# A change to a kernel

A Trainium2 kernel in raw Bass. Each change is traced through the code before it is run; then its result is given, and at the end why.

## The inputs

From the reference program:

~~~python
D_MODEL = 1024
BATCH = 1
SEQ = 512
DEPTH = 2
HEAD_DIM = 64
N_HEADS = D_MODEL // HEAD_DIM
N_KV_HEADS = 4
GRID_W = 64
NA_ROWS_MAX = 8
NA_COLS = 16
WINDOW = 128
BLOCK = 128
N_BUCKETS = 32
MAX_EXACT = 8
MAX_DISTANCE = 128
D_FF = 4 * D_MODEL
N_MIXERS = 2
N_A_LAYERS = (DEPTH + 1) // 2
N_B_LAYERS = DEPTH // 2
EPS = 1e-6
kernel_name = "hybrid_natten_swa_sqrelu_encoder"
_drawn_inputs = setup_inputs
def setup_inputs(seed: int = 0) -> dict:
    key = jax.random.key(seed)
    ks = jax.random.split(key, 14)
    f32 = jnp.float32
    D = D_MODEL
    kvd = N_KV_HEADS * HEAD_DIM
    res_scale = (2 * DEPTH) ** -0.5
    return {
        "x": jax.random.normal(ks[0], (BATCH, SEQ, D), f32),
        "mix_norm": 1.0 + 0.01 * jax.random.normal(ks[1], (DEPTH, D), f32),
        "mlp_norm": 1.0 + 0.01 * jax.random.normal(ks[2], (DEPTH, D), f32),
        "final_norm": 1.0 + 0.01 * jax.random.normal(ks[3], (D,), f32),
        "na_w_qkv": jax.random.normal(ks[4], (N_A_LAYERS, D, 3 * D), f32) * D ** -0.5,
        "na_rpb": 0.1 * jax.random.normal(ks[5], (N_A_LAYERS, N_HEADS, 2 * NA_ROWS_MAX - 1, 2 * NA_COLS - 1), f32),
        "na_w_o": jax.random.normal(ks[6], (N_A_LAYERS, D, D), f32) * D ** -0.5 * res_scale,
        "swa_w_qkv": jax.random.normal(ks[7], (N_B_LAYERS, D, D + 2 * kvd), f32) * D ** -0.5,
        "swa_sinks": 0.5 * jax.random.normal(ks[8], (N_B_LAYERS, N_HEADS), f32),
        "swa_w_o": jax.random.normal(ks[9], (N_B_LAYERS, D, D), f32) * D ** -0.5 * res_scale,
        "t5_rel_table": 0.1 * jax.random.normal(ks[10], (N_BUCKETS, N_HEADS), f32),
        "mlp_w_in": jax.random.normal(ks[11], (DEPTH, D, D_FF), f32) * D ** -0.5,
        "mlp_w_out": jax.random.normal(ks[12], (DEPTH, D_FF, D), f32) * D_FF ** -0.5 * res_scale,
    }
def setup_inputs(seed=0):
    import zlib
    import numpy as np
    out = dict(_drawn_inputs(seed))
    spreads = {}
    factors = {'mix_norm': 8.0,
     'mlp_norm': 6.749,
     'final_norm': 36.432,
     'na_rpb': 7.66,
     'swa_sinks': 8.0,
     't5_rel_table': 33.43}
    for name, (base, spread) in spreads.items():
        noise = np.random.default_rng([zlib.crc32(name.encode()), seed]).standard_normal(out[name].shape)
        drawn = base * np.exp(spread * noise) if base else spread * noise
        out[name] = __import__('jax').numpy.asarray(drawn.astype(out[name].dtype))
    for name, factor in factors.items():
        out[name] = (out[name] * factor).astype(out[name].dtype)
    return out
~~~

## The kernel

This version passes the check below. Parts that the changes do not touch are left out, as marked.

~~~python
import numpy as np
from contextlib import ExitStack
import concourse.bass as bass
from concourse import mybir
F32 = mybir.dt.float32
F32R = mybir.dt.float32r
ALU = mybir.AluOpType
ACT = mybir.ActivationFunctionType
P = 128
D, SEQ, FF = 1024, 512, 4096
HD, HEADS, KV = 64, 16, 4
TURN = 32
ROWS, COLS = 8, 64
NA_COLS = 16
KT = D // P
PAIRS = HEADS // 2
QT = SEQ // P
BLOCKS = 8
CHUNK = BLOCKS * P
# ... lines 20 to 27 left out
RPB_R, RPB_C = 2 * ROWS - 1, 2 * NA_COLS - 1
PITCH = 64
BIAS_RUN = (ROWS - 1) * PITCH + BIASC
SW_FIRST = [0, 4, 1, 2, 3, 5]
SW_BLOCKS = [(0, 2), (0, 3), (1, 3), (2, 2)]
# ... lines 33 to 37 left out
CH_SW, CH_SWO, CH_MLP1 = 96, 108, 116
CHUNKS = 180
GR_NA, GR_NAO, GR_MLP0, GR_SW, GR_SWO, GR_MLP1 = 0, 24, 32, 80, 92, 100
EARLY = 4
EARLY_BLOCKS = ([(g, k) for g in (0, 1) for k in range(4)]
                + [(g, k) for g in (0, 1) for k in (4, 5)] + [(0, 6), (1, 6), (2, 0), (3, 0)]
# ... lines 44 to 49 stand in the diff
TI_NA, TI_MLP0, TI_SW, TI_MLP1 = 0, 16, 48, 58
NORMS = 5
class At:
    def __init__(self, a, b=0, i=None):
        self.a, self.b, self.i = a, b, i
    def __add__(self, n):
        return At(self.a + n, self.b, self.i)
    def __mul__(self, n):
        return At(self.a * n, self.b * n, self.i)
    @property
    def v(self):
        return self.a if self.i is None or self.b == 0 else self.i * self.b + self.a
    @property
    def half(self):
        return At(self.a // 2, self.b // 2, self.i)
    @property
    def odd(self):
        return self.a % 2
def encoder(nc, xT, wstream, gains, rpb, sinks, rel_table, na_mask, onehot, out):
    t5_dram = nc.dram_tensor("t5_shifted", (QC, HEADS, T5_W), F32, kind="Internal").ap()
    rden_dram = nc.dram_tensor("inverse_sums", (2, TURN, P), F32, kind="Internal").ap()
    rpb_dram = nc.dram_tensor("rpb_reversed", (HEADS, RPB_R * PITCH), F32, kind="Internal").ap()
    with ExitStack() as ctx:
        def sb(name, shape, dt=F32):
            return ctx.enter_context(nc.sbuf_tensor(name, shape, dt))
        def sem(name):
            return ctx.enter_context(nc.semaphore(name))
        x = sb("x_res", [P, KT, SEQ])
        h_hi, h_lo = sb("h_hi", [P, KT, SEQ], F32R), sb("h_lo", [P, KT, SEQ], F32R)
        w_raw = sb("w_raw", [P, 2, CHUNK])
        w_hi, w_lo = sb("w_hi", [P, 2, CHUNK], F32R), sb("w_lo", [P, 2, CHUNK], F32R)
# ... lines 81 to 92 left out
        rpb_pad, rpb_in = sb("rpb_pad", [HEADS, RPB_R, PITCH]), sb("rpb_in", [HEADS, RPB_R, RPB_C])
# ... lines 94 to 96 left out
        scaled = sb("scaled", [P, 2, SEQ])
# ... lines 98 to 102 left out
        eps, one = sb("eps", [P, 1]), sb("one", [P, 1])
        sink, nsink = sb("sink", [P, HEADS]), sb("nsink", [P, HEADS])
        table = sb("table", [32, HEADS])
# ... lines 106 to 108 left out
        t5_row = vT[0:HEADS, :]
        last_std = sb("last_std", [P, 2, 2])
        sw_sink, sw_nsink = sb("sw_sink", [P, 2, 2]), sb("sw_nsink", [P, 2, 2])
        acc = [ctx.enter_context(nc.psum_tensor(f"acc{n}", [P, SEQ], F32)) for n in range(2)]
# ... lines 113 to 116 left out
        w_landed = [sem("w_landed0"), sem("w_landed1")]
        x_landed = [sem(f"x_landed{k}") for k in range(KT)]
        gain_landed, consts_landed, table_landed = sem("gain_landed"), sem("consts_landed"), sem("table_landed")
        rpb_landed, rpb_stored, t5_stored = sem("rpb_landed"), sem("rpb_stored"), sem("t5_stored")
        na_bias_landed = [sem("na_bias_landed0"), sem("na_bias_landed1")]
        t5_bias_landed = [sem("t5_bias_landed0"), sem("t5_bias_landed1")]
        y_stored, sinks_placed, rpb_reversed = sem("y_stored"), sem("sinks_placed"), sem("rpb_reversed")
        filled, pool_filled, ident_made = sem("filled"), sem("pool_filled"), sem("ident_made")
        t5_product, t5_cleared, t5_made = sem("t5_product"), sem("t5_cleared"), sem("t5_made")
        nsink_made = sem("nsink_made")
        w_hi_made, w_split, w_used = sem("w_hi_made"), sem("w_split"), sem("w_used")
        acc_taken = sem("acc_taken")
        early_done = sem("early_done")
        squared, tile_hi, tile_split = sem("squared"), sem("tile_hi"), sem("tile_split")
        x_prepared, h_split, sq_cleared = sem("x_prepared"), sem("h_split"), sem("sq_cleared")
        keys_doubled = sem("keys_doubled")
        idle_made, h_low, first_hi = sem("idle_made"), sem("h_low"), sem("first_hi")
        first_rstd_done, first_rstd_made = sem("first_rstd_done"), sem("first_rstd_made")
        stat_done, std_made, rstd_made = sem("stat_done"), sem("std_made"), sem("rstd_made")
        bias_made, logits_begun = sem("bias_made"), sem("logits_begun")
# ... lines 137 to 142 stand in the diff
        den_made, exp_made, na_first_logits = sem("den_made"), sem("exp_made"), sem("na_first_logits")
        o_shifted = sem("o_shifted")
        first_logits, first_queries_hi = sem("first_logits"), sem("first_queries_hi")
        o_hi_made, o_split = sem("o_hi_made"), sem("o_split")
        y_made = sem("y_made")
        last_rstd_done = sem("last_rstd_done")
# ... lines 149 to 154 left out
        def f32(ap):
            return ap.bitcast(F32)
# ... lines 157 to 168 left out
        def rpb_rows(heads, r):
            first = rpb_dram[heads, 1 + PITCH * r:]
            return bass.AP(first.tensor, first.offset, [[1, QC], [RPB_R * PITCH, 2], [1, BIAS_RUN]])
# ... lines 172 to 176 left out
        TOP, BOTTOM = slice(0, HD), slice(HD, P)
        na_probs = probs[:, 0:QT * ROWS * WC].rearrange("p (j n) -> p j n", j=QT)
        HEAD_ROWS = (TOP, BOTTOM)
        def q_stack(odd, hh):
            return (u_lo if hh else u_hi)[:, 8 + odd, :]
# ... lines 182 to 202 left out
        def sw_pt_part(t, n):
            first, blocks = SW_BLOCKS[n]
            first -= n // 2
            return sw_pt[:, t, first:first + blocks, :, n % 2, :].rearrange("p b h q -> p (b h) q")
        def sw_unit_by(p, n, by):
            return p + (n + by) // 4, (n + by) % 4
# ... lines 209 to 214 left out
        def _(sp):
            def load_weights(c, place=None):
                if c.a >= 2 or c.b:
                    sp.wait_ge(w_split, (c + -1).v)
                sp.dma_start(w_raw[:, c.odd, :], wstream[c.v if place is None else place]).then_inc(w_landed[c.odd], 16)
            def turn_inverse(p, g):
                sp.wait_ge(inv_turned, (p * 2 + (g + 1)).v)
                if p.a >= 1:
                    sp.wait_ge(o_summed, (p * 2 + (HEADS - 1 + g)).v)
# ... lines 224 to 265 left out
        def _(pool):
# ... lines 267 to 273 left out
            first = PITCH - NA_COLS - RPB_C
            nc.gpsimd.tensor_copy(rpb_pad[:, :, first:first + RPB_C], rpb_in[:, ::-1, ::-1]).then_inc(rpb_reversed, 1)
            pool.wait_ge(rpb_reversed, 1)
            pool.dma_start(rpb_dram, rpb_pad[:].rearrange("h r u -> h (r u)")).then_inc(rpb_stored, 16)
            def load_na_bias(pair):
                heads = bass.ds((pair * 2).v, 2)
                if pair.a >= 2 or pair.b:
                    pool.wait_ge(bias_made, (pair * 2 + -2).v)
                for r in range(ROWS):
                    pool.dma_start(bias[QC * r:QC * (r + 1), pair.odd, :, ROWS * PITCH - BIAS_RUN:],
                                   rpb_rows(heads, r)).then_inc(na_bias_landed[pair.odd], 16)
            def masked_bias(pair, g):
                if g == 0:
                    pool.wait_ge(na_bias_landed[pair.odd], ((pair.half + 1) * (16 * ROWS)).v)
                if pair.a >= 1 or pair.b:
                    pool.wait_ge(logits_made, (pair * 2 + (g - 1)).v)
                for i in range(4):
                    rows, j = bias_rows(pair.odd, i // 2), 2 * g + i % 2
# ... lines 292 to 295 left out
            def split_weights(c):
                pool.wait_ge(w_hi_made, c + 1)
                pool.wait_ge(w_split, c)
                nc.gpsimd.tensor_tensor(w_lo[:, c % 2, :], w_raw[:, c % 2, :], f32(w_hi[:, c % 2, :]),
                                        ALU.subtract).then_inc(w_split, 1)
            def load_t5_bias(pair):
                heads = bass.ds((pair * 2).v, 2)
                for a in range(P // QC):
# ... lines 304 to 309 stand in the diff
                nc.gpsimd.tensor_copy(sw_nsink[:, pair.odd, :], nsink[:, heads]).then_inc(sinks_placed, 1)
            pool.wait_ge(rpb_stored, 16)
            load_na_bias(At(0))
            pool.dma_start(sink[:], sinks.partition_broadcast(P)).then_inc(consts_landed, 16)
# ... lines 314 to 320 left out
            with pool.Fori(0, PAIRS // 2 - 1) as i:
                for n in range(1, 3):
                    pair = At(n, 2, i)
                    masked_bias(pair, 0)
                    load_na_bias(pair + 1)
                    masked_bias(pair, 1)
# ... lines 327 to 331 left out
            pool.wait_ge(bias_made, HEADS)
            pool.wait_ge(t5_stored, 16 * QC)
            pool.wait_ge(nsink_made, 1)
            for pair in range(2):
                load_t5_bias(At(pair))
                place_sinks(At(pair))
            split_weights(CH_MLP0 + 2)
            for kv in range(2):
                pool.wait_ge(tile_split, TI_SW + 2 * kv + 1)
                for hh in range(2):
# ... lines 342 to 347 stand in the diff
                    pool.wait_ge(probs_made, (pair * 4 + (UNITS_NA - 4)).v)
# ... lines 349 to 354 stand in the diff
            def product(dst, a, b, start, stop):
                nc.tensor.matmul(dst, a[0], b[0], start=start, stop=False)
                nc.tensor.matmul(dst, a[0], b[1], start=False, stop=False)
                return nc.tensor.matmul(dst, a[1], b[0], start=False, stop=stop)
            def h_tile(k):
                return h_hi[:, k, :], h_lo[:, k, :]
            def u_tile(k):
                return u_hi[:, k, :], u_lo[:, k, :]
            def part(c, g, tile, ks, k0=0, first=True, last=True, taken=False, bank=None, weights=None):
                hi, lo = weights or (w_hi[:, c.odd, :], w_lo[:, c.odd, :])
                bank = acc[g.odd][:] if bank is None else bank
                if ks[0] == 0:
                    pe.wait_ge(w_split, (c + 1).v)
                    if first and g.a >= 2 and not taken:
                        pe.wait_ge(acc_taken, (g + -1).v)
                for k in ks:
                    b = slice(k * P, (k + 1) * P)
                    ins = product(bank, (hi[:, b], lo[:, b]), tile(k0 + k),
                                  first and k == 0, last and k == BLOCKS - 1)
# ... lines 374 to 379 stand in the diff
                    (g, k), c, b = EARLY_BLOCKS[n], n // BLOCKS, slice(n % BLOCKS * P, (n % BLOCKS + 1) * P)
                    if n % BLOCKS == 0:
                        pe.wait_ge(w_split, ch + c + 1)
                    if k == 0 and g < 2:
                        pe.wait_ge(acc_taken, gr + g - 1)
                    if k == 0 and g == 2:
                        pe.wait_ge(logits_made, UNITS_NA + (4 * PAIRS if heads_before else 0))
                    if 2 * (k + 1) > heads:
                        heads = 2 * (k + 1)
                        pe.wait_ge(o_split, heads_before + heads)
                    bank = acc[g][:] if g < 2 else s_ps[:, g - 2, :]
                    odd = (ch + c) % 2
                    ins = product(bank, (w_hi[:, odd, b], w_lo[:, odd, b]), u_tile(k), k == 0, k == KT - 1)
                    if n % BLOCKS == BLOCKS - 1:
                        ins.then_inc(w_used, 1)
                    elif k == KT - 1:
                        ins.then_inc(early_done, 1)
# ... lines 397 to 408 left out
            def first_groups():
                for k in ALL:
                    pe.wait_ge(h_low, k + 1)
                    part(At(0), At(0), h_tile, [k])
                    if k == 1:
                        part(At(1), At(1), h_tile, [0])
                    if k == KT - 1:
                        first_statistics()
                    if k >= 1:
                        part(At(1), At(1), h_tile, [k])
# ... lines 419 to 422 left out
                part(At(2), At(2), h_tile, ALL, taken=True, bank=first_values, weights=(spare_hi, spare_lo))
# ... lines 424 to 475 left out
            def na_v_blocks(p, batch):
                if batch == 0:
                    pe.wait_ge(acc_taken, (p * 3 + (GR_NA + 3)).v)
# ... lines 479 to 484 left out
            def na_step(m, dense=True):
                p, c, g = m + -1, m * 3 + CH_NA, m * 3 + GR_NA
                def dense_part(n, first=0, last=KT):
                    if dense:
                        part(c + n, g + n, h_tile, ALL[first:last])
                    else:
                        start, stop = NA_EARLY[n]
                        early_part(CH_NAO, GR_NAO, 0, start + first, min(start + last, stop))
# ... lines 493 to 505 left out
            def output_projection(ch, gr, heads_before, start, with_table):
# ... lines 507 to 513 left out
                for n in range(2):
                    pe.wait_ge(acc_taken, gr + n + 1)
# ... lines 516 to 518 left out
            def last_group(split):
                pe.wait_ge(tile_split, split + HALF)
                for n, t in enumerate(half_tokens):
                    pe.wait_ge(acc_taken, LAST_G + n - 1)
                    bank = acc[1 - n][:, t]
                    for c in range(2):
                        if n == 0:
                            pe.wait_ge(w_split, CHUNKS - 1 + c)
# ... lines 527 to 540 left out
                    ins.then_inc(w_used, 1)
# ... lines 542 to 554 left out
            def mlp(ch, gr, ti, norm):
                for half in range(2):
                    c0, g0 = ch + 32 * half, gr + 24 * half
                    start = 0
                    if half == 0:
                        part_after_norm(At(c0), At(g0), norm)
                        part(At(c0 + 1), At(g0 + 1), h_tile, ALL)
                        start = 1
                    with pe.Fori(start, HALF // 2) as i:
                        for n in range(2):
                            part(At(c0 + n, 2, i), At(g0 + n, 2, i), h_tile, ALL)
                    split = ti + HALF * half
                    def down(n, i):
                        c, g = At(c0 + HALF + 2 * n, 4, i), At(g0 + HALF + n, 2, i)
                        pe.wait_ge(tile_split, split + BLOCKS)
                        part(c, g, u_tile, ALL, 0, True, False)
                        pe.wait_ge(tile_split, split + HALF - 2)
                        part(c + 1, g, u_tile, range(6), BLOCKS, False, True)
                        pe.wait_ge(tile_split, split + HALF)
                        part(c + 1, g, u_tile, range(6, BLOCKS), BLOCKS, False, True)
# ... lines 575 to 578 left out
                    if ends:
                        down(KT - 2, None)
                        last_group(split)
            def sw_scores(p, n):
                if n == 0:
# ... lines 584 to 589 stand in the diff
                    queries, keys = q_stack(p.odd, hh)[:, P * n:P * (n + 1)], slice(P * kb, P * (kb + nb))
                    nc.tensor.matmul(s_ps[:, hh, 0:nb * P], queries, k_stack_hi(p.odd, hh)[:, keys], start=True, stop=False)
                    ins = nc.tensor.matmul(s_ps[:, hh, 0:nb * P], queries, k_stack_lo(p.odd, hh)[:, keys], start=False,
                                           stop=True)
                ins.then_inc(scores_done, 1)
# ... lines 595 to 602 left out
            def sw_values(p, g):
                pe.wait_ge(pt_split, (sw_unit(p, 2 * g + 1) + 1).v)
                pe.wait_ge(o_summed, (p * 2 + (HEADS - 1 + g)).v)
# ... lines 606 to 617 left out
            def sw_v_blocks(kv):
                pe.wait_ge(acc_taken, GR_SW + 2 * kv + 3)
                if kv:
                    pe.wait_ge(v_split, UNITS_NA + 1)
                transpose_v([vT[:, b * P:(b + 1) * P] for b in range(QT)])
            def sw_step(m, before=True, last=None):
                p, c, g = m + -1, m + (CH_SW + 4), m + (GR_SW + 4)
                def dense_part(n):
# ... lines 626 to 647 stand in the diff
            pe.wait_ge(ident_made, 1)
            first_groups()
            na_step(At(1))
            with pe.Fori(0, 3) as i:
                for n in range(2):
                    na_step(At(2 + n, 2, i))
            na_step(At(8), dense=False)
            output_projection(CH_NAO, GR_NAO, 0, NA_EARLY[-1][1], True)
            mlp(CH_MLP0, GR_MLP0, TI_MLP0, 1)
            part_after_norm(At(CH_SW), At(GR_SW), 2)
            part(At(CH_SW + 1), At(GR_SW + 1), h_tile, ALL)
            part(At(CH_SW + 2), At(GR_SW + 2), h_tile, ALL)
            part(At(CH_SW + 3), At(GR_SW + 3), h_tile, range(4))
            sw_v_blocks(0)
# ... lines 662 to 670 stand in the diff
                for n in range(2):
                    sw_step(At(2 + n, 2, i))
            sw_step(At(6))
# ... lines 674 to 680 stand in the diff
        @block.scalar
        def _(act):
            def split_weights(c):
                if c.a >= 2:
                    act.wait_ge(w_used, (c + -1).v)
                act.wait_ge(w_landed[c.odd], ((c.half + 1) * 16).v)
                nc.scalar.copy(w_hi[:, c.odd, :], w_raw[:, c.odd, :]).then_inc(w_hi_made, 1)
            def prepare_x(n, k, landed):
# ... lines 689 to 693 left out
                if n < NORMS - 1:
                    nc.scalar.activation(h_hi[:, k.v, :], x[:, k.v, :], ACT.Copy, scale=gain_of(n, k))
# ... lines 696 to 720 left out
            def tile_high(g, e, dst, square=None, order=None):
                act.wait_ge(acc_taken, (g + 1).v)
                src = scaled[:, e.odd, :]
# ... lines 724 to 729 left out
            def queries_high(m):
                first = m.a == 0 and m.b == 0
                act.wait_ge(acc_taken, GR_SW + 2 if first else (m + (GR_SW + 5)).v)
                src = scaled[:, 1 if first else m.odd, :]
                nc.scalar.copy(q_stack(m.odd, 0)[TOP, :], src[TOP, :]).then_inc(first_queries_hi, 1)
                nc.scalar.copy(q_stack(m.odd, 1)[BOTTOM, :], src[BOTTOM, :]).then_inc(tile_hi, 1)
            def keys_high(kv):
                act.wait_ge(acc_taken, GR_SW + 3 * kv + 1)
# ... lines 738 to 803 left out
            def output_projection(ch, gr, norm):
                split_weights(At(ch + EARLY))
                for k in range(KT):
                    prepare_x(norm, At(k), lambda: act.wait_ge(acc_taken, gr + k + 1))
# ... lines 808 to 810 left out
            def last_squares():
                act.wait_ge(h_split, KT * NORMS - 2)
                for n, t in enumerate(half_tokens):
                    act.wait_ge(acc_taken, LAST_G + 1 + n)
# ... lines 815 to 822 left out
            def mlp(ch, gr, ti, sq, norm):
                for half in range(2):
# ... lines 825 to 838 left out
                    def down(n, i):
# ... lines 840 to 844 left out
                        if half == 1:
                            prepare_x(norm + 1, m, lambda: act.wait_ge(acc_taken, (g + 1).v))
# ... lines 847 to 857 left out
            def sw_exp(p, n, hh):
                g = n // 2
                if hh == 0:
                    act.wait_ge(first_logits, (p * 4 + (n + 1)).v)
                else:
                    act.wait_ge(logits_made, (sw_unit(p, n) + 1).v)
                ins = exponent(sw_probs(n, hh), g, 2 * hh + n % 2)
                if hh == 1:
                    ins.then_inc(probs_made, 1)
            def sw_sinks(p, g):
                if g == 0:
                    act.wait_ge(sinks_placed, (p + 1).v)
                for hh in range(2):
                    s = slice(2 * hh, 2 * hh + 2)
                    ins = nc.scalar.activation(esink[:, g, s], nmax[:, g, s], ACT.Exp, bias=sw_sink[:, p.odd, hh:hh + 1])
                ins.then_inc(esink_made, 1)
            def sw_pt_high(p, n):
                act.wait_ge(pt_done, (sw_unit(p, n) + 1).v)
                nc.scalar.copy(sw_pt_part(0, n), pt_ps[:, 0:2 * SW_BLOCKS[n][1], :]).then_inc(pt_hi_made, 1)
            def sw_o_high(p, g):
                act.wait_ge(o_summed, (p * 2 + (HEADS + g + 1)).v)
# ... lines 879 to 900 stand in the diff
            split_weights(At(0))
            act.wait_ge(gain_landed, 16)
            for k in range(KT):
                act.wait_ge(x_landed[k], 16)
                nc.scalar.activation(h_hi[:, k, :], x[:, k, :], ACT.Copy, scale=gain[:, k:k + 1]).then_inc(first_hi, 1)
# ... lines 906 to 911 left out
            na_step(At(1), before=False)
# ... lines 913 to 915 left out
            na_step(At(8), dense=False)
# ... lines 917 to 921 left out
            split_weights(At(CH_SW + 2))
            keys_high(0)
            split_weights(At(CH_SW + 3))
            queries_high(At(0))
            split_weights(At(CH_SW + 4))
            v_high(At(UNITS_NA), sw_v_hi[:, 0:4, :, :])
            split_weights(At(CH_SW + 5))
            keys_high(1)
            split_weights(At(CH_SW + 6))
            v_high(At(UNITS_NA + 1), sw_v_hi[:, 4:8, :, :])
            sw_step(At(1), before=False)
            with act.Fori(0, 3) as i:
                for n in range(2):
# ... lines 935 to 942 stand in the diff
        @block.vector
        def _(dve):
            def split_weights(c):
                dve.wait_ge(w_hi_made, (c + 1).v)
                nc.vector.tensor_tensor(w_lo[:, c.odd, :], w_raw[:, c.odd, :], f32(w_hi[:, c.odd, :]),
                                        ALU.subtract).then_inc(w_split, 1)
            def clear_squares(n):
                nc.vector.memset(sqsum[:], 0.0).then_inc(sq_cleared, 1)
            def finish_x(n, k):
                tile = k + KT * n
                dve.wait_ge(x_prepared, (tile + 1).v)
                if n < NORMS - 1:
                    nc.vector.scalar_tensor_tensor(out=h_lo[:, k.v, :], in0=x[:, k.v, :],
                                                   scalar=gain[:, bass.ds(tile.v, 1)], in1=f32(h_hi[:, k.v, :]),
                                                   op0=ALU.mult, op1=ALU.subtract).then_inc(h_low, 1)
# ... lines 958 to 966 left out
            def scale(c, g, dst, factor, op=ALU.mult, order=lambda t: t, bank=None):
                bank = acc[g.odd][:] if bank is None else bank
                dve.wait_ge(w_used, (c + 1).v)
                nc.vector.scalar_tensor_tensor(out=dst, in0=order(bank), scalar=factor,
                                               in1=order(rstd[:]), op0=op, op1=ALU.mult).then_inc(acc_taken, 1)
            def scale_tile(c, g, e, factor, op=ALU.mult):
                if e.a >= 2:
                    dve.wait_ge(tile_split, (e + -1).v)
                scale(c, g, scaled[:, e.odd, :], factor, op)
            def tile_low(e, dst, hi, order=(lambda t: t, lambda t: t)):
                dve.wait_ge(tile_hi, (e + 1).v)
                nc.vector.tensor_tensor(order[0](dst), order[1](scaled[:, e.odd, :]), order[0](f32(hi)),
                                        ALU.subtract).then_inc(tile_split, 1)
            def v_low(batch, hi, lo):
                dve.wait_ge(v_hi_made, (batch + 1).v)
                nc.vector.tensor_tensor(lo, misc_ps[:].rearrange("p n (h d) -> p n h d", h=2), f32(hi),
                                        ALU.subtract).then_inc(v_split, 1)
            def pt_low(unit, blocks):
                dve.wait_ge(pt_hi_made, (unit + 1).v)
                nc.vector.tensor_tensor(pt_lo[:, 0:blocks, :], pt_ps[:, 0:blocks, :], f32(pt_hi[:, 0:blocks, :]),
                                        ALU.subtract).then_inc(pt_split, 1)
# ... lines 988 to 1004 left out
            def na_o_low(p, g):
                unit = p * 2 + g
                dve.wait_ge(o_hi_made, (unit + 1).v)
                nc.vector.tensor_tensor(half_tiles(u_lo[:, p.v, :], g), o_t.rearrange("p j (r c) -> p j r c", c=QC),
                                        half_tiles(f32(u_hi[:, p.v, :]), g), ALU.subtract).then_inc(o_split, 1)
# ... lines 1010 to 1025 left out
            def first_low(k):
                dve.wait_ge(first_hi, k + 1)
                nc.vector.scalar_tensor_tensor(out=h_lo[:, k, :], in0=x[:, k, :], scalar=gain[:, k:k + 1],
                                               in1=f32(h_hi[:, k, :]), op0=ALU.mult, op1=ALU.subtract).then_inc(h_low, 1)
# ... lines 1030 to 1036 left out
            def first_tiles():
                dve.wait_ge(w_hi_made, 3)
                nc.vector.tensor_tensor(spare_lo, w_raw[:, 0, :], f32(spare_hi), ALU.subtract).then_inc(w_split, 1)
# ... lines 1040 to 1081 left out
            def add_to_x(c, g, k):
                dve.wait_ge(w_used, (c + 1).v)
                nc.vector.tensor_tensor(x[:, k.v, :], acc[g.odd][:], x[:, k.v, :], ALU.add).then_inc(acc_taken, 1)
            def add_early(ch, done_before, k):
                if k < EARLY - 1:
                    dve.wait_ge(early_done, done_before + k + 1)
                else:
                    dve.wait_ge(w_used, ch + EARLY)
                bank = acc[k][:] if k < 2 else s_ps[:, k - 2, :]
                nc.vector.tensor_tensor(x[:, k, :], bank, x[:, k, :], ALU.add).then_inc(acc_taken, 1)
# ... lines 1092 to 1107 left out
            def last_norm():
                def add(n):
                    t = half_tokens[n]
                    dve.wait_ge(w_used, CHUNKS - 1 + n)
                    nc.vector.tensor_tensor(x[:, KT - 1, t], acc[1 - n][:, t], x[:, KT - 1, t],
                                            ALU.add).then_inc(acc_taken, 1)
# ... lines 1114 to 1132 left out
            def mlp(ch, gr, ti, norm):
                for half in range(2):
# ... lines 1135 to 1143 left out
                    if half == 0:
                        hidden(At(0), split=False)
                        dve.wait_ge(w_split, c0 + 3)
# ... lines 1147 to 1172 left out
            def sw_logits(p, n):
                unit = sw_unit(p, n)
                dve.wait_ge(scores_done, (unit + 1).v)
                if n == 0:
                    dve.wait_ge(t5_bias_landed[p.odd], ((p.half + 1) * (16 * P // QC)).v)
                    dve.wait_ge(sinks_placed, (p + 1).v)
                dve.wait_ge(pt_done, (unit + -1).v)
                dve.sem_inc(logits_begun, 1)
                kb, nb = SW_BLOCKS[n]
                at = (kb - n + 1) * P
                for hh in range(2):
                    ins = logits(sw_probs(n, hh), s_ps[:, hh, 0:nb * P], bias[:, p.odd, hh, at:at + nb * P], sw_nsink[:, p.odd, hh:hh + 1],
                                 n // 2, 2 * hh + n % 2)
                    if hh == 0:
                        ins.then_inc(first_logits, 1)
                ins.then_inc(logits_made, 1)
            def sw_inverse(p, g):
                made = p * 4 + (HEADS + 2 * g)
                dve.wait_ge(esink_made, (p * 2 + (g + 1)).v)
                nc.vector.tensor_tensor(dens_of(rden, g), rsum[:, g, :], esink[:, g, :], ALU.add).then_inc(den_made, 1)
                dve.wait_ge(den_made, (made + 1).v)
                if p.b or p.a or g:
                    dve.wait_ge(inv_turned, (p * 2 + g).v)
                else:
                    dve.wait_ge(inv_cleared, 1)
                nc.vector.reciprocal(sw_inv[:, g, 0:QT], dens_of(rden, g)).then_inc(den_made, 1)
                dve.wait_ge(den_made, (made + 2).v)
                nc.vector.transpose(sw_turned[:, g, :], sw_inv[:, g, :]).then_inc(inv_turned, 1)
            def sw_pt_low(p, n):
                dve.wait_ge(pt_hi_made, (sw_unit(p, n) + 1).v)
                nc.vector.tensor_tensor(sw_pt_part(1, n), pt_ps[:, 0:2 * SW_BLOCKS[n][1], :], f32(sw_pt_part(0, n)),
                                        ALU.subtract).then_inc(pt_split, 1)
            def sw_normalise(p, g):
                dve.wait_ge(pv_done, (sw_unit(p, 2 * g + 1) + 1).v)
                dve.wait_ge(rden_landed[g], ((p + 1) * 32).v)
                if p.a or p.b:
                    dve.wait_ge(o_split, (p * 2 + (HEADS - 1 + g)).v)
                bank = flat(sw_bank(g)).rearrange("p (h n) -> p h n", h=2)
                for hh in range(2):
                    rows = HEAD_ROWS[hh]
                    ins = nc.vector.tensor_tensor(sw_o[g][rows, :], bank[rows, hh, :], sw_rden[rows, g, :], ALU.mult)
                ins.then_inc(o_summed, 1)
            def sw_o_low(p, g):
                dve.wait_ge(o_hi_made, (p * 2 + (HEADS + g + 1)).v)
                nc.vector.tensor_tensor(half_blocks(u_lo[:, p.v, :], g), sw_o[g], half_blocks(f32(u_hi[:, p.v, :]), g),
                                        ALU.subtract).then_inc(o_split, 1)
            def scale_first_queries():
                scale_tile(At(CH_SW + 1), At(GR_SW + 1), At(TI_SW + 1), HD ** -0.5)
            def scale_queries(m):
                scale_tile(m + (CH_SW + 4), m + (GR_SW + 4), m + (TI_SW + 2), HD ** -0.5)
# ... lines 1223 to 1229 stand in the diff
                        dve.wait_ge(tile_hi, TI_SW + 2 if first else (m + (TI_SW + 3)).v)
                    own, other = HEAD_ROWS[hh], HEAD_ROWS[1 - hh]
                    ins = nc.vector.tensor_tensor(q_stack(m.odd, hh)[other, :], src[own, :],
                                                  f32(q_stack(m.odd, hh)[own, :]), ALU.subtract)
                ins.then_inc(tile_split, 1)
            def keys_low(kv):
                dve.wait_ge(tile_hi, TI_SW + 2 * kv + 1)
                for hh in range(2):
                    own = HEAD_ROWS[hh]
                    ins = nc.vector.tensor_tensor(k_stack_lo(kv, hh)[own, :], scaled[own, 0, :],
                                                  f32(k_stack_hi(kv, hh)[own, :]), ALU.subtract)
# ... lines 1241 to 1271 stand in the diff
            dve.wait_ge(filled, 1)
            nc.vector.tensor_copy(idle_a[:], ones[:]).then_inc(idle_made, 1)
            nc.vector.tensor_copy(idle_b[:].rearrange("p (a b) -> p a b", a=QT),
                                  ones[:, None, :].to_broadcast([P, QT, P])).then_inc(idle_made, 1)
# ... lines 1276 to 1289 left out
            na_step(At(1), before=False)
# ... lines 1291 to 1293 left out
            na_step(At(8), dense=False)
# ... lines 1295 to 1301 left out
            nc.vector.tensor_copy(t5_row[:, P - 1:P - 1 + RELS], flat(misc_ps[:])[0:HEADS, 0:RELS]).then_inc(t5_made, 1)
# ... lines 1303 to 1306 left out
            scale_tile(At(CH_SW), At(GR_SW), At(TI_SW), 1.0)
            split_weights(At(CH_SW + 2))
            keys_low(0)
            scale_first_queries()
            split_weights(At(CH_SW + 3))
            queries_low(At(0))
            dve.wait_ge(t5_stored, 16 * QC)
            scale(At(CH_SW + 2), At(GR_SW + 2), vT[:, :], 1.0)
            split_weights(At(CH_SW + 4))
            v_low(At(UNITS_NA), sw_v_hi[:, 0:4, :, :], sw_v_lo[:, 0:4, :, :])
            scale_tile(At(CH_SW + 3), At(GR_SW + 3), At(TI_SW + 2), 1.0)
            split_weights(At(CH_SW + 5))
            keys_low(1)
            dve.wait_ge(vt_done, UNITS_NA + 1)
            scale(At(CH_SW + 4), At(GR_SW + 4), vT[:, :], 1.0)
            sw_logits(At(0), 0)
            v_low(At(UNITS_NA + 1), sw_v_hi[:, 4:8, :, :], sw_v_lo[:, 4:8, :, :])
            sw_step(At(1), before=False)
            with dve.Fori(0, 3) as i:
# ... lines 1326 to 1335 stand in the diff
            sw_o_low(At(7), 1)
            output_projection(CH_SWO, GR_SWO, 3)
            mlp(CH_MLP1, GR_MLP1, TI_MLP1, 3)
def blocks_of(w):
    k, m = w.shape
    t = w.reshape(k // P, P, m // P, P).transpose(2, 0, 1, 3).reshape(-1, BLOCKS, P, P)
    return t.transpose(0, 2, 1, 3).reshape(-1, P, CHUNK)
def projection_blocks(w):
    t = w.reshape(KT, P, KT, P).transpose(2, 0, 1, 3)
    early = np.stack([t[g, k] for g, k in EARLY_BLOCKS]).reshape(EARLY, BLOCKS, P, P)
# ... lines 1346 to 1368 left out
def kernel(x, mix_norm, mlp_norm, final_norm, na_w_qkv, na_rpb, na_w_o, swa_w_qkv, swa_sinks, swa_w_o,
# ... lines 1370 to 1376 left out
    sw_q = sw[:, :D].reshape(D, HEADS, HD)[:, heads].reshape(D, D)
# ... lines 1378 to 1409 left out
~~~

## The check

Each version is built for the chip and then run in the instruction-level simulator with its race detector on. The run must end, and the outputs must be finite and agree with the reference within bounds. A version can fail by a data race, a semaphore race, a deadlock, NaN or inf, wrong values, a read of memory that it has not written, or a refusal by the build. The simulator fills memory that was never written with NaN and refuses most reads of bytes that still belong to an earlier tile.

## Change 1, to the kernel above

~~~diff
--- before.py
+++ after.py
@@ -44,6 +44,7 @@
                 + [(g, k) for k in range(1, 5) for g in (2, 3)]
                 + [(g, k) for k in (5, 6) for g in (2, 3)] + [(g, 7) for g in range(EARLY)])
 LAST_OUT = 24
+SW_PRODUCTS = (14, 17, 19, 22, 24, 0, 3, 7, 10, 14)
 NA_EARLY = [(0, 8), (8, 14), (14, 20)]
 SPLIT_AFTER = {0: 5, 2: 6, 4: 7, 6: 8, 7: 9}
 UNITS_NA = 2 * PAIRS
@@ -137,6 +138,7 @@
         scores_done, logits_made, probs_made = sem("scores_done"), sem("logits_made"), sem("probs_made")
         pt_done, pt_hi_made, pt_split, pv_done = sem("pt_done"), sem("pt_hi_made"), sem("pt_split"), sem("pv_done")
         o_added, o_summed, esink_made = sem("o_added"), sem("o_summed"), sem("esink_made")
+        first_queries_lo = sem("first_queries_lo")
         inv_cleared, inv_turned = sem("inv_cleared"), sem("inv_turned")
         rden_stored, rden_landed = ([sem(f"{n}{g}") for g in range(2)] for n in ("rden_stored", "rden_landed"))
         vt_done, v_hi_made, v_split = sem("vt_done"), sem("v_hi_made"), sem("v_split")
@@ -304,6 +306,11 @@
                     at = P - QC - QC * a
                     pool.dma_start(bias[QC * a:QC * (a + 1), pair.odd, :, 0:BAND], t5_dram[:, heads, at:at + BAND]
                                    ).then_inc(t5_bias_landed[pair.odd], 16)
+            def queries_low(m):
+                own, other = HEAD_ROWS
+                pool.wait_ge(first_queries_hi, (m + 1).v)
+                nc.gpsimd.tensor_tensor(q_stack(m.odd, 0)[other, :], scaled[own, m.odd, :], f32(q_stack(m.odd, 0)[own, :]),
+                                        ALU.subtract).then_inc(first_queries_lo, 1)
             def place_sinks(pair):
                 heads = bass.ds((pair * 2).v, 2)
                 nc.gpsimd.tensor_copy(sw_sink[:, pair.odd, :], sink[:, heads])
@@ -342,6 +349,7 @@
                     nc.gpsimd.tensor_copy(k_stack_lo(kv, hh)[HEAD_ROWS[1 - hh], :],
                                           f32(k_stack_lo(kv, hh)[HEAD_ROWS[hh], :])).then_inc(keys_doubled, 1)
                     pool.wait_ge(keys_doubled, 2 * kv + hh + 1)
+            queries_low(At(1))
             with pool.Fori(1, PAIRS // 2) as i:
                 for n in range(2):
                     pair = At(n, 2, i)
@@ -349,6 +357,7 @@
                     pool.wait_ge(esink_made, (pair * 2 + -2).v)
                     load_t5_bias(pair)
                     place_sinks(pair)
+                    queries_low(pair)
             split_weights(CH_MLP1 + 2)
         @block.tensor
         def _(pe):
@@ -374,6 +383,16 @@
                 if ks[-1] == BLOCKS - 1:
                     ins.then_inc(w_used, 1)
             ALL = range(BLOCKS)
+            def part_products(c, g, start, stop):
+                if start == 0:
+                    pe.wait_ge(w_split, (c + 1).v)
+                    pe.wait_ge(acc_taken, (g + -1).v)
+                for i in range(start, stop):
+                    k, (w, h) = i // 3, ((w_hi, h_hi), (w_hi, h_lo), (w_lo, h_hi))[i % 3]
+                    ins = nc.tensor.matmul(acc[g.odd][:], w[:, c.odd, k * P:(k + 1) * P], h[:, k, :], start=i == 0,
+                                           stop=i == 3 * BLOCKS - 1)
+                if stop == 3 * BLOCKS:
+                    ins.then_inc(w_used, 1)
             def early_part(ch, gr, heads_before, start, stop):
                 heads = 0
                 for n in range(start, stop):
@@ -584,6 +603,8 @@
                     first = p.a == 0 and p.b == 0
                     pe.wait_ge(tile_split, TI_SW + 2 if first else (p + (TI_SW + 3)).v)
                     pe.wait_ge(keys_doubled, 2 if first else 4)
+                    if not first:
+                        pe.wait_ge(first_queries_lo, p.v)
                 pe.wait_ge(logits_made, sw_unit(p, n).v)
                 kb, nb = SW_BLOCKS[n]
                 for hh in range(2):
@@ -626,22 +647,26 @@
                     if last == 8:
                         early_part(CH_SWO, GR_SWO, HEADS, n + 4, n + 5)
                     elif n < 4:
-                        part(c, g, h_tile, [4 + n])
+                        part_products(c, g, SW_PRODUCTS[n], SW_PRODUCTS[n + 1])
                     elif last == 7:
                         early_part(CH_SWO, GR_SWO, HEADS, n - 4, n - 3)
                     else:
-                        part(c + 1, g + 1, h_tile, [n - 4])
+                        part_products(c + 1, g + 1, SW_PRODUCTS[n + 1], SW_PRODUCTS[n + 2])
                 for n in range(4):
                     if before or n >= 1:
                         sw_transpose(*sw_unit_by(p, n, -1))
+                    if n == 1:
+                        sw_scores(p, 2)
                     dense_part(2 * n)
-                    if n < 3 or last != 8:
+                    if n != 1 and (n < 3 or last != 8):
                         sw_scores(*sw_unit_by(p, n, 1))
                     dense_part(2 * n + 1)
                     if n == 0 and before:
                         sw_values(p + -1, 1)
                     if n == 2:
                         sw_values(p, 0)
+                    if n == 3 and last == 8:
+                        dense_part(2 * n + 2)
             pe.wait_ge(idle_made, 2)
             keep_busy(12)
             pe.wait_ge(filled, 1)
@@ -662,9 +687,9 @@
             part(At(CH_SW + 3), At(GR_SW + 3), h_tile, range(4, 8))
             part(At(CH_SW + 4), At(GR_SW + 4), h_tile, ALL)
             sw_scores(At(0), 0)
-            part(At(CH_SW + 5), At(GR_SW + 5), h_tile, range(2))
+            part_products(At(CH_SW + 5), At(GR_SW + 5), 0, 6)
             sw_v_blocks(1)
-            part(At(CH_SW + 5), At(GR_SW + 5), h_tile, range(2, 4))
+            part_products(At(CH_SW + 5), At(GR_SW + 5), 6, SW_PRODUCTS[0])
             pe.wait_ge(v_split, UNITS_NA + 2)
             sw_step(At(1), before=False)
             with pe.Fori(0, 2) as i:
@@ -674,7 +699,7 @@
             sw_step(At(7), last=7)
             sw_step(At(8), last=8)
             sw_transpose(At(7), 3)
-            early_part(CH_SWO, GR_SWO, HEADS, 12, 16)
+            early_part(CH_SWO, GR_SWO, HEADS, 13, 16)
             sw_values(At(7), 1)
             output_projection(CH_SWO, GR_SWO, HEADS, 2 * BLOCKS, False)
             mlp(CH_MLP1, GR_MLP1, TI_MLP1, 3)
@@ -879,22 +904,27 @@
                 nc.scalar.copy(half_blocks(u_hi[:, p.v, :], g), sw_o[g]).then_inc(o_hi_made, 1)
             def sw_step(m, before=True, dense=True):
                 p = m + -1
-                for n in range(4):
-                    if before or n >= 1:
-                        sw_pt_high(*sw_unit_by(p, n, -1))
-                    if n == 0 and before:
-                        sw_o_high(p + -1, 0)
-                    if n == 2 and dense:
-                        queries_high(m)
-                    sw_exp(p, n, 0)
-                    sw_exp(p, n, 1)
-                    if n == 1:
-                        sw_sinks(p, 0)
-                    if n == 2 and before:
-                        sw_o_high(p + -1, 1)
-                    if n == 3:
-                        split_weights(m + (CH_SW + 6))
-                        sw_sinks(p, 1)
+                if before:
+                    sw_pt_high(p + -1, 3)
+                for n in range(2):
+                    for hh in range(2):
+                        sw_exp(p, n, hh)
+                sw_sinks(p, 0)
+                sw_pt_high(p, 0)
+                if before:
+                    sw_o_high(p + -1, 0)
+                sw_pt_high(p, 1)
+                for hh in range(2):
+                    sw_exp(p, 2, hh)
+                if dense:
+                    queries_high(m)
+                if before:
+                    sw_o_high(p + -1, 1)
+                sw_exp(p, 3, 0)
+                sw_pt_high(p, 2)
+                sw_exp(p, 3, 1)
+                split_weights(m + (CH_SW + 6))
+                sw_sinks(p, 1)
             act.dma_start(gain[:], gains).then_inc(gain_landed, 16)
             act.wait_ge(filled, 2)
             load_sqrt()
@@ -935,8 +965,8 @@
                     sw_step(At(2 + n, 2, i))
             sw_step(At(8), dense=False)
             sw_pt_high(At(7), 3)
+            split_weights(At(CH_SWO + 3))
             sw_o_high(At(7), 0)
-            split_weights(At(CH_SWO + 3))
             sw_o_high(At(7), 1)
             output_projection(CH_SWO, GR_SWO, 3)
             mlp(CH_MLP1, GR_MLP1, TI_MLP1, 32, 3)
@@ -1223,7 +1253,7 @@
             def queries_low(m):
                 first = m.a == 0 and m.b == 0
                 src = scaled[:, 1 if first else m.odd, :]
-                for hh in range(2):
+                for hh in range(0 if first else 1, 2):
                     if hh == 0:
                         dve.wait_ge(first_queries_hi, (m + 1).v)
                     else:
@@ -1241,31 +1271,33 @@
                 ins.then_inc(tile_split, 1)
             def sw_step(m, before=True, dense=True):
                 p = m + -1
-                for n in range(4):
-                    if n == 0 and before:
-                        sw_normalise(p + -1, 0)
-                    if before or n >= 1:
-                        sw_pt_low(*sw_unit_by(p, n, -1))
-                    if n == 0 and before:
-                        sw_inverse(p + -1, 1)
-                    if n < 3 or dense:
-                        sw_logits(*sw_unit_by(p, n, 1))
-                    if n == 0:
-                        split_weights(m + (CH_SW + 5))
-                    if n == 0 and before:
-                        sw_o_low(p + -1, 0)
-                    if n == 1 and dense:
-                        scale_queries(m)
-                    if n == 1:
-                        sw_inverse(p, 0)
-                    if n == 2 and before:
-                        sw_normalise(p + -1, 1)
-                    if n == 2 and dense:
-                        queries_low(m)
-                    if n == 2 and before:
-                        sw_o_low(p + -1, 1)
-                    if n == 3 and not dense:
-                        split_weights(m + (CH_SW + 6))
+                if before:
+                    sw_inverse(p + -1, 1)
+                    sw_pt_low(p + -1, 3)
+                sw_logits(p, 1)
+                split_weights(m + (CH_SW + 5))
+                if before:
+                    sw_normalise(p + -1, 0)
+                sw_pt_low(p, 0)
+                sw_logits(p, 2)
+                if dense:
+                    scale_queries(m)
+                sw_pt_low(p, 1)
+                if before:
+                    sw_o_low(p + -1, 0)
+                sw_logits(p, 3)
+                if before:
+                    sw_normalise(p + -1, 1)
+                if dense:
+                    queries_low(m)
+                sw_inverse(p, 0)
+                sw_pt_low(p, 2)
+                if dense:
+                    sw_logits(p + 1, 0)
+                if before:
+                    sw_o_low(p + -1, 1)
+                if not dense:
+                    split_weights(m + (CH_SW + 6))
             nc.vector.memset(sw_inv[:], 1.0).then_inc(inv_cleared, 1)
             nc.vector.memset(ones[:], 1.0).then_inc(filled, 1)
             nc.vector.memset(eps[:], EPS).then_inc(filled, 1)
@@ -1326,10 +1358,10 @@
                 for n in range(2):
                     sw_step(At(2 + n, 2, i))
             sw_step(At(8), dense=False)
+            sw_inverse(At(7), 1)
             sw_pt_low(At(7), 3)
-            sw_inverse(At(7), 1)
+            split_weights(At(CH_SWO + 3))
             sw_normalise(At(7), 0)
-            split_weights(At(CH_SWO + 3))
             sw_o_low(At(7), 0)
             sw_normalise(At(7), 1)
             clear_squares(3)
~~~

### Trace

1. Hunks in order.
- `SW_PRODUCTS`: ten matmul indices.
- New semaphore `first_queries_lo`.
- New Pool `queries_low(m)`: writes `q_stack(m.odd, 0)[BOTTOM]` from `scaled[TOP, m.odd]` and `q_stack(m.odd, 0)[TOP]`; waits `first_queries_hi`, increments `first_queries_lo`.
- Pool calls `queries_low(At(1))` before its loop.
- Pool calls `queries_low(pair)` in the loop.
- PE `part_products`: single matmuls into `acc[g.odd]`; `w_split`, `acc_taken`, `w_used`.
- PE `sw_scores` waits `first_queries_lo`.
- PE `sw_step`: `part_products`, earlier `sw_scores(p, 2)`, extra `dense_part(8)`.
- Chunk CH_SW+5 as products 0..6 and 6..14.
- Tail `early_part` starts at 13.
- ACT `sw_step` reordered; ACT tail swaps two calls.
- DVE `queries_low` drops hh=0 unless first.
- DVE `sw_step` and tail reordered.

2. Product coverage. n=0..3 give 14-17, 17-19, 19-22, 22-24 on chunk c; n=4..7 take indices n+1, n+2: 0-3, 3-7, 7-10, 10-14 on chunk c+1. Each chunk gets 24 matmuls, `start` at i=0, `stop` and `w_used` at 24. Operand order (hi,hi), (hi,lo), (lo,hi) equals `product`. The start waits equal those of `part`, with g.a ≥ 2. Early blocks: last=7 gives 0..3; last=8 gives 4..11 plus `dense_part(8)` = 12; the tail gives 13..15. Nothing is skipped or repeated.

3. Block 12 moved before `sw_transpose(At(7), 3)`. EARLY_BLOCKS[12] = (0, 6): waits `o_split` ≥ 16+14 = 30, the increment of DVE `sw_o_low(6, 1)` at the end of step 8. It needs ACT `sw_o_high(6, 1)`, which needs `sw_normalise(6, 1)`, which needs `sw_values(6, 1)` at PE n=0. On DVE it follows `sw_pt_low(7, 2)`, fed by `sw_transpose(7, 2)`, issued before block 12. No cycle.

4. Counts of `first_queries_lo`. Pool increments for m=1, then loop i=1..3 gives pairs 2..7: seven. PE waits p for p=1..7. ACT `queries_high` runs for m=0..7, so `first_queries_hi` reaches 8; Pool m=7 waits 8. Counts agree.

5. Which `scaled` slot? `scale_queries(m)` writes slot of e = 48+m+2, parity m; Pool reads `m.odd`. The write is ordered through `acc_taken` → ACT copy → `first_queries_hi`.

6. Is Pool's read of `scaled[TOP, m.odd]` ordered before the rewrite in `scale_queries(m+2)`? The `tile_split` wait no longer covers the top half. Chain: Pool(m) → PE `sw_scores(m, 0)` at step m n=3 → `scores_done` → DVE `sw_logits(m, 0)` at the end of step m → later DVE `scale_queries(m+2)`, which also waits `w_used` from matmuls after those scores. Closed by `pe.wait_ge(first_queries_lo, p.v)`.

7. Pool's write to `q_stack(m.odd, 0)[BOTTOM]` against PE reads of pair m-2. ACT `queries_high(m)` waits `acc_taken` m+GR_SW+5, from `scale` after `w_used` of chunk m+CH_SW+4, finished at step m `dense_part(3)`. The last read, `sw_scores(m-2, 3)`, is issued in step m-1; the Trainium skill, "TensorE: Matmul & The Clock Gate", says matmuls finish in program order. Ordered. The mirror write `q_stack(m.odd, 0)[TOP]` read by Pool(m) is rewritten at m+2 after the same chain as step 6.

8. Legality of the Pool operand. Both inputs are SBUF starting at partition 0; the output starts at 64 with dtype float32r, as `w_lo` in Pool `split_weights`. The printed Pool key doubling also writes the other half from `HEAD_ROWS[hh]`. Starts 0 and 64, 64 partitions. Whether a two-input Pool op may shift partitions: the Trainium skill does not say it is refused. `nc.gpsimd` with no PSUM operand. Its neighbours `place_sinks` and `load_t5_bias` touch other buffers.

9. Does Pool blocking cause deadlock? Iteration for pair q waits `probs_made` and `esink_made` ≥ 2q-2 (`sw_sinks(q-2, 1)`, end of ACT step q-1), then loads bias, places sinks, blocks on `queries_high(q)` in ACT step q. Before that ACT needs `sinks_placed` ≥ q (pair q-1, placed an iteration earlier). `queries_low(At(1))` waits on ACT step 1, which needs keys doubled (Pool, earlier) and sinks of pair 0. Pair q+1 loads need end of ACT step q, which needs nothing from pair q+1. No cycle.

10. Cross-engine cycle in step m, p=m-1. The body of `sw_transpose` is left out; it plausibly waits `probs_made` unit+1 and `pt_split` unit. PE: T(p-1,3), S(p,1), V(p-1,1), T(p,0), S(p,2), dense 2,3, T(p,1), S(p,3), V(p,0), T(p,2), S(p+1,0).
- DVE `sw_inverse(p-1,1)` needs ACT end of previous step: done. `sw_pt_low(p-1,3)` needs T(p-1,3) and ACT's first op.
- `sw_logits(p,1)` needs S(p,1), `pt_done` unit-1. V(p-1,1) needs `o_summed` 2(p-1)+16, for m = 3 and later from `sw_normalise(p-2,1)` in the previous step.
- T(p,0) needs exp(p,0), after logits(p,0) of the previous step. ACT `sw_pt_high(p,0)` follows exp(p,1), needing logits(p,1): available.
- DVE `split_weights(m+CH_SW+5)` needs ACT's split at the end of step m-1. `sw_normalise(p-1,0)` waits `o_split` 2(p-1)+15, for m = 3 and later `sw_o_low(p-2,0)`: done.
- S(p,2) waits `logits_made` of (p,1). `sw_logits(p,2)`, then `scale_queries` needs dense 3: no DVE wait inside.
- T(p,1) after `sw_pt_low(p,0)`; ACT `sw_o_high(p-1,0)` then `sw_pt_high(p,1)`; DVE `sw_pt_low(p,1)`, `sw_o_low(p-1,0)` proceed.
- dense 4 waits `acc_taken` g, from `scale_queries(m-1)`. V(p,0) waits `o_summed` 2p+15, `sw_normalise(p-1,0)`.
- DVE `queries_low(m)` needs ACT `queries_high(m)`, after exp(p,2): available. `sw_pt_low(p,2)` needs ACT `sw_pt_high(p,2)`, after exp(p,3,0) and T(p,2). S(p+1,0) needs `tile_split` and Pool. All resolve.

11. Reuse of `sw_o[g]`. `sw_normalise(p,g)` waits `o_split` 2p+15+g. For g=1 that is 2p+16, `sw_o_low(p-1,1)`; for g=0, `sw_o_low(p-1,0)`. Increment order on DVE stays 0,1 per pair, so both reads are covered.

12. Reuse of `rsum`, `nmax`, `esink`. `exponent` and `logits` bodies are left out. `sw_inverse(p,0)` now runs late, after `sw_logits(p,3)`; ACT rewrites `esink[0]` and `rsum[0]` in the next step after `first_logits` from `sw_logits(p+1,0)`, later on DVE, with `den_made` waited between. `sw_inverse(p-1,1)` precedes `sw_logits(p,2)`. `nmax[0]` is rewritten by `sw_logits(p+1,0)`; its reader `sw_sinks(p,0)` is waited by `sw_inverse(p,0)`, now just before. `nmax[1]` likewise via `sw_inverse(p-1,1)`. Does `esink_made` cover `rsum`? `sw_sinks` follows the exps on ACT in both groups.

13. `sw_probs` and `pt_ps`. `sw_logits` waits `pt_done` unit-1, unchanged; `sw_pt` writes by `sw_pt_high(p,0)` follow T(p,0), issued after V(p-1,1); n=1 after V(p-1,1), n=2 after V(p,0). `sw_pt_high(p,1)` rewrites group-1 blocks read by V(p-1,1): earlier matmul, covered by `pt_done`. `sw_rden` reload waits `o_summed` in `turn_inverse`; the rest is left out.

14. Weighing. Counts match, no cycle was found, and each reuse has a printed chain. The riskiest new access is Pool's partition-shifted subtract reading `scaled[TOP]`, closed by `pe.wait_ge(first_queries_lo, p.v)` and the `w_used` wait in `scale`. Remaining doubt lies in omitted bodies. The forecast is a pass.

Verdict before the run: it passes the check (chance of passing: 66 in 100).

### Result

The version failed with a data race.

~~~text
RaceCondition: Serialization hazard (Pool instruction with Q7 core 0 writing SBUF partitions 64-79 then Pool instruction with Q7 core 4 writing SBUF partitions 64-79): the earlier instruction is Pool instruction #184 and engine Pool is only synchronized with Pool instructions through #183 when the current instruction issues; two Q7 cores both reading, or both writing, the same 16 SBUF partitions at the same time can corrupt data and hang the Pool engine (seen on trn2 hardware). Make the Pool engine wait for the earlier instruction's completion before it issues the current one.
Earlier instruction:
I-558 :  PL TensorTensor wait:S[first_queries_hi]>=2 out=[dt.float32r@u_hi_set+528896:[[8192, 64], [1, 512]]] in=[dt.float32@scaled_set+512:[[1024, 64], [1, 512]], dt.float32@u_hi_set+4608:[[8192, 64], [1, 512]]] op=AluOpType.subtract  update:S[first_queries_lo]++1
Current instruction:
I-614 :  PL TensorCopy out=[dt.float32@sw_sink_set:[[4, 128], [1, 2]]] in=[dt.float32@sink_set:R[Pool_tmp_617][[16, 128], [1, 2]]] 
~~~

## Trying a fix

The message names two Pool instructions. The earlier, `queries_low(At(1))`, reads partitions 0-63 and writes 64-127, so its core 0 writes 64-79. The current one, the `sw_sink` copy of `place_sinks` in the loop, starts at partition 0, so its core 4 writes 64-79. Pool has waited through #183, likely the last key doubling, but not for #184. The change added this shifted subtract without a completion wait; `probs_made` and `esink_made` do not supply one. Pool must wait for `first_queries_lo` at m, right after issuing it, which also covers the final `split_weights`. The mirror order has the same slip: `place_sinks(pair)` writes 128 partitions just before `queries_low(pair)`. `queries_high(pair)` implies only `sinks_placed` of pair, while that placement brings it to pair + 1. That count needs a wait too.

~~~diff
--- before.py
+++ after.py
@@ -309,7 +309,9 @@
             def queries_low(m):
                 own, other = HEAD_ROWS
+                pool.wait_ge(sinks_placed, (m + 1).v)
                 pool.wait_ge(first_queries_hi, (m + 1).v)
                 nc.gpsimd.tensor_tensor(q_stack(m.odd, 0)[other, :], scaled[own, m.odd, :], f32(q_stack(m.odd, 0)[own, :]),
                                         ALU.subtract).then_inc(first_queries_lo, 1)
+                pool.wait_ge(first_queries_lo, m.v)
             def place_sinks(pair):
                 heads = bass.ds((pair * 2).v, 2)
~~~

Both neighbours of each shifted subtract are now complete before the next core mapping starts. `sinks_placed` is 2 before m=1 and m+1 before each later m; `first_queries_lo` is m after the subtract. Both waits concern earlier Pool work, so neither adds a cross-engine cycle. The remaining risk is a second fault hidden behind this one, in the reordered vector and scalar steps whose helper bodies are partly left out. Chance of passing: 80 in 100.

The patched version passed the check.

The run confirms that with both waits the check passes; neither was tried alone, so the `sinks_placed` wait, whose fault no run reported, is not proven, and the patched version was not run on a chip. The patch cures the fault: Pool waits for the real completions. It gives up overlap between Pool's own instructions and keeps every part of the change. That #183 is the last key doubling is a guess.

## Why change 1 failed

The rule that decides comes from the message: two Q7 cores must not both write, or both read, the same 16 SBUF partitions at once, even in different buffers. The Trainium skill, "GPSIMD Engine Reference", says consecutive Pool instructions are no barrier between cores. Before the change, each shifted key copy was followed by `pool.wait_ge(keys_doubled, 2 * kv + hh + 1)`, and `place_sinks` shifts nothing. The message reports corruption and hangs on trn2.

The trace in hindsight. Step 8 went wrong: "Its neighbours `place_sinks` and `load_t5_bias` touch other buffers." It assumed that Pool instructions on disjoint buffers need no order, and did not ask which core writes which partitions once the output starts at 64 and the inputs at 0. It also closed legality on an absence of any refusal, which is no evidence that the order is safe.

The same step cited the key doubling as precedent and passed over the next printed line, a Pool wait on its own shifted copy; the new `queries_low` came without one. Step 14 named the right instruction but closed only its cross-engine read of `scaled`. It also says that each reuse has a printed chain, while steps 12 and 13 rest partly on left-out bodies. The counts in steps 2, 3, 4, 10 and 11 recount correctly.

Some sources in step 10 hold only for m = 2 and later. For m = 1 the split that DVE's `split_weights(m+CH_SW+5)` needs is ACT's `split_weights(At(CH_SW + 6))` before step 1. For m = 1 the `acc_taken` count that dense 4 waits for comes from `scale(At(CH_SW + 4), At(GR_SW + 4), vT[:, :], 1.0)`, and from `scale_queries(m-1)` only for m = 2 and later. None of this bore on the failure.

To carry over. When a change adds or moves a Pool compute instruction, count its Q7 cores from the start partition of each operand. Compare it with the Pool instructions before and after it whose completion Pool has not waited for. Where two different cores would both write, or both read, the same 16 SBUF partitions, Pool must wait for the earlier instruction's completion before it issues the later one, even where the buffers differ. Instructions that give those partitions to the same core need no such wait for this hazard.
